# A change to a kernel

A Trainium2 kernel in raw Bass. Each change is traced through the code before it is run; then its result is given, and at the end why.

## The inputs

From the reference program:

~~~python
D_MODEL = 2048
BATCH = 1
SEQ = 256
DEPTH = 1
HEAD_DIM = 128
ROPE_FRAC_DIV = 4
ROPE_DIM = HEAD_DIM // ROPE_FRAC_DIV
ROPE_THETA = 500000.0
DSA_HEADS = 8
DSA_W = DSA_HEADS * HEAD_DIM
DSA_Q_RANK = 512
IDX_HEADS = 16
IDX_DIM = 64
IDX_ROPE_DIM = IDX_DIM // ROPE_FRAC_DIV
IDX_TOPK = 256
IDX_Q_BLOCK = 128
MOBA_HEADS = 8
MOBA_W = MOBA_HEADS * HEAD_DIM
MOBA_BLOCK = 256
MOBA_TOPK = 3
MOBA_Q_BLOCK = 32
MEM_LEN = 256
MEM_HEADS = 4
MEM_HEAD_DIM = 128
MEM_W = MEM_HEADS * MEM_HEAD_DIM
D_FF = 4 * D_MODEL
EPS = 1e-6
IN_SIZES = (DSA_Q_RANK, DSA_W, DSA_W, IDX_DIM, IDX_HEADS, MOBA_W, MOBA_W, MOBA_W, D_MODEL, D_MODEL)
IN_COLS = DSA_Q_RANK + 2 * DSA_W + IDX_DIM + IDX_HEADS + 3 * MOBA_W + 2 * D_MODEL
N_HEADS = D_MODEL // HEAD_DIM
N_FOX_HEADS = N_HEADS // 2
N_NSA_HEADS = N_HEADS - N_FOX_HEADS
NSA_GROUP = 4
NSA_KV_HEADS = N_NSA_HEADS // NSA_GROUP
D_MIX = (N_FOX_HEADS + N_NSA_HEADS) * HEAD_DIM
CMP_BLOCK = 32
CMP_STRIDE = 16
SLC_BLOCK = 64
SLC_TOPK = 16
def setup_inputs(seed=0):
    out = dict(first_inputs(seed))
    for name, value in second_inputs(seed + 1).items():
        if name != "x":
            out[name + "_2"] = value
    return out
def setup_inputs(seed=0):
    import zlib
    import numpy as np
    out = dict(_drawn_inputs(seed))
    spreads = {}
    factors = {'g_mix': 3.197,
     'g_cq': 4.022,
     'g_mem_q': 8.0,
     'g_mem_kv': 8.0,
     'g_ff': 2.864,
     'attn_norm_2': 4.362,
     'fox_q_norm_2': 8.0,
     'fox_k_norm_2': 8.0,
     'nsa_q_norm_2': 8.0,
     'cmp_k_norm_2': 8.0,
     'slc_k_norm_2': 8.0,
     'win_k_norm_2': 8.0,
     'cmp_pos_k_2': 30.991,
     'cmp_pos_v_2': 21.368,
     'ffn_norm_2': 4.322}
    for name, (base, spread) in spreads.items():
        noise = np.random.default_rng([zlib.crc32(name.encode()), seed]).standard_normal(out[name].shape)
        drawn = base * np.exp(spread * noise) if base else spread * noise
        out[name] = __import__('jax').numpy.asarray(drawn.astype(out[name].dtype))
    for name, factor in factors.items():
        out[name] = (out[name] * factor).astype(out[name].dtype)
    return out
~~~

## The kernel

This version passes the check below. Parts that the changes do not touch are left out, as marked.

~~~python
from contextlib import ExitStack
import numpy as np
import concourse.bass as bass
from concourse import mybir
F32 = mybir.dt.float32
F32R = mybir.dt.float32r
I32 = mybir.dt.int32
ALU = mybir.AluOpType
ACT = mybir.ActivationFunctionType
AX = mybir.AxisListType
P = 128
SEQ = 256
NT = SEQ // P
D = 2048
KT = D // P
CH = 512
HD = 128
EPS = 1e-6
NEG = -1e30
FAR = 1e33
TAKEN = -3.0e38
SCALE = HD ** -0.5
TOPK = min(256, SEQ // 4)
IDX_H, IDX_D = 16, 64
W_IDX_SCALE = IDX_H ** -0.5 * IDX_D ** -0.5
ROPE_HALF = 16
THETA = 500000.0
FF = 8192
FF2 = 5632
RING = 4
GROUP = 2 * CH
CMP_N, CMP_STRIDE, CMP_LEN = 15, 16, 32
NSA_HEADS, KV_HEADS = 8, 2
SLOPES = [2.0 ** (-8.0 * (h + 1) / NSA_HEADS) for h in range(NSA_HEADS)]
MAGIC = 12582912.0
TWO_PI = (6.28125, float(np.float32(2 * np.pi - 6.28125) - np.float32(2 * np.pi - 6.28125) % np.float32(2.0 ** -20)))
TWO_PI = TWO_PI + (2 * np.pi - TWO_PI[0] - TWO_PI[1],)
PI_IN = 3.1415925
CQ, KA, VA, KIDX, QB, KB, VB, GLA, GLB = 0, 512, 1536, 2560, 2640, 3664, 4688, 5712, 7760
QF, KF, VF, FG, QN, KC, KS, KW, GT = 0, 1024, 2048, 3072, 3080, 4104, 4616, 5128, 5640
NSA_SHARES = (6, 13, 12, 9, 9, 9)
VA_PART, VF_PART = 368, 352
G_ROWS = {"g_mix": 0, "g_mem_q": 16, "g_mem_kv": 32, "g_ff": 48, "attn_norm_2": 64, "ffn_norm_2": 80,
          "g_cq": 96, "fox_q_norm_2": 100, "fox_k_norm_2": 101, "nsa_q_norm_2": 102, "cmp_k_norm_2": 103,
          "slc_k_norm_2": 104, "win_k_norm_2": 105, "g_final": 106}
N_GROWS = 122
def gemm(w, row0, col0, kt, src, k0=0, width=CH, need=(), rows=False, step=(0, 0), cols2=None, kind="gemm", gk=2, **more):
    return dict(w=w, row0=row0, col0=col0, kt=kt, src=src, k0=k0, n=width, need=need, rows=rows, step=step,
                cols2=cols2, kind=kind, gk=gk, count=8 if kind == "cmp" else kt // gk, **more)
def groups_of(c):
    return [("G", dict(chunk=c, i=i)) for i in range(c["count"])]
def weave(c, side=(), start=1):
    main, side = groups_of(c), list(side)
    slots = len(main) - start + 1
    out, done = [], 0
    for i, item in enumerate(main):
        out.append(item)
        if i + 1 >= start:
            want = -(-len(side) * (i + 2 - start) // slots)
            out += side[done:want]
            done = want
    out += side[done:] + [("E", c)]
    return [x for item in out for x in (item if isinstance(item, list) else [item])]
def lead(c, steps, ahead=2):
    out = list(steps[:ahead])
    for i, item in enumerate(groups_of(c)):
        out += [item] + list(steps[ahead + i:ahead + i + 1])
    return out + [("E", c)]
def alternate(c1, c2):
    one, two = groups_of(c1), groups_of(c2)
    return one[:2] + [x for pair in zip(one[2:], two) for x in pair] + [("E", c1)] + two[-2:] + [("E", c2)]
def squares(m, c=None, of="x"):
    return ("Q", dict(of=of, m=m, rows=c or dict(r_fixed=0)))
def turn(src, col, to, k, rows, **more):
    return ("T", dict(src=src, col=col, to=to, k=k, rows=rows, **more))
def turns(c, to, k, **more):
    return [turn("stage", 2 * i * P, to, k + 2 * i, c, **more) for i in range(2)]
def filled(steps):
    return [(what["k"], what) for _, what in steps]
# ... lines 80 to 109 left out
def cut(steps, n, weights=None):
    weights = weights or [1] * n
    ends = [sum(weights[:i]) * len(steps) // sum(weights) for i in range(n + 1)]
    return [steps[a:b] for a, b in zip(ends, ends[1:])]
# ... lines 114 to 117 left out
    def w_in(col, ev, **more):
        return gemm("w_in", 0, col, KT, "A", ev=ev, rstd="h", **more)
    cq = gemm("w_in", 0, CQ, KT, "A", need=filled(xt), ev="cq", rstd="h", rows=True)
# ... lines 121 to 131 left out
    idx = w_in(VA + va_cut[2], "idx", width=KIDX + 80 - VA - va_cut[2], off=va_cut[2], rows=True)
# ... lines 133 to 191 left out
    def up(i, half, **more):
        return gemm("w_ff1", 0, (2 * i + half) * CH, KT, "A", ev="relu2", rstd="h", step=(0, 2 * CH), rows=True, **more)
# ... lines 194 to 222 left out
    def w_in2(col, ev, **more):
        return gemm("w_in_2", 0, col, KT, "A", ev=ev, rstd="h", **more)
# ... lines 225 to 253 left out
    for m, (name, col, i, gain, scale) in enumerate((("qf", QF, 0, "fox_q_norm_2", SCALE), ("kf", KF, 0, "fox_k_norm_2", None),
                                                     ("qf", QF, 1, "fox_q_norm_2", SCALE), ("kf", KF, 1, "fox_k_norm_2", None))):
# ... lines 256 to 270 left out
    def gate(i, **more):
        return gemm("w_gate_2", 0, i * CH, KT, "A", ev="silu", rstd="h", step=(0, CH), **more)
    def up2(i):
        return gemm("w_up_2", 0, i * CH, KT, "A", ev="glu", rstd="h", step=(0, CH), rows=True)
# ... lines 275 to 292 left out
COUNTS = "gcjurs"
def number(segments):
    n = dict.fromkeys(COUNTS, 0)
    groups, landed, out = [], [0] * RING, []
    def take(what, key):
        what[key], what["ref_" + key] = n[key], n[key]
        n[key] += 1
        return what
    sums = 0
    for items, reps in segments:
        start, mine, at = dict(n), [], len(groups)
        for kind, what in items:
# ... lines 305 to 320 left out
            if kind == "E" and what["rows"]:
                if what.get("ev") not in WHOLE:
                    n["r"] += 1
                    what["r"] = what["ref_r"] = n["r"]
                if what.get("ev") in STAGED:
                    take(what, "s")
            if "rows" in what and isinstance(what["rows"], dict):
                what["rows_r"] = what["rows"].get("r_fixed", what["rows"].get("ref_r"))
                what["rows_s"] = what["rows"].get("ref_s")
                what["rows_c"] = what["rows"].get("ref_c") if what["rows"].get("ev") in WHOLE else None
            if kind == "Q":
                sums += 1
            elif kind == "rstd":
                what["sums"] = sums
            if kind == "load_mem":
                what["after_j"] = what["after"]["ref_j"]
            mine.append(what)
        per = {k: n[k] - start[k] for k in COUNTS}
        if reps > 1:
            assert per["g"] % RING == per["c"] % 2 == per["j"] % 2 == per["s"] % 2 == 0
            seen = set()
            for what in mine:
                for k in COUNTS:
                    if "ref_" + k in what and (id(what), k) not in seen:
                        seen.add((id(what), k))
                        what["ref_" + k] += per[k] * (reps - 1)
            turn_groups = groups[at:]
            for t in range(1, reps):
                groups += [dict(x, landed=x["landed"] + t * per["g"] // RING * 16) for x in turn_groups]
            landed = [x + (reps - 1) * per["g"] // RING * 16 for x in landed]
            for k in COUNTS:
                n[k] += per[k] * (reps - 1)
        out.append((items, reps, per))
    return out, groups
WHOLE = {"plain", "glu", "addx"}
STAGED = {"cq", "rope", "ropei", "idx", "plain", "hnorm", "kv", "relu2"}
class Turn:
    def __init__(self, i=0, per=None):
        per = per or dict.fromkeys(COUNTS, 0)
        self.g, self.r, self.i = i * per["g"], i * per["r"], i
        self.lo = i * (per["g"] // RING)
        self.landed = i * (per["g"] // RING * 16)
        self.c2, self.j2 = i * (per["c"] // 2), i * (per["j"] // 2)
def wait(eng, sem, n, moved=0):
    if n > 0 or not isinstance(moved, int):
        assert n > 0
        eng.wait_ge(sem, n + moved)
def two_blocks(nc, a, out):
    segments, groups = number(plan())
    ctx = ExitStack()
    with ctx:
        def sb(name, shape, dt=F32):
            return ctx.enter_context(nc.sbuf_tensor(name, shape, dt))
        def sem(name):
            return ctx.enter_context(nc.semaphore(name))
# ... lines 376 to 380 left out
        whi, wlo = w_split[:, 0], w_split[:, 1]
        heads = sb("heads", [P, 12288])
        stage = sb("stage", [P, 2, NT, CH])
        s_sb = sb("s_sb", [P, 2, 512])
        pt_sb = sb("pt_sb", [P, 9 * P])
        scratch, act_junk = sb("scratch", [P, CH]), sb("act_junk", [P, CH])
# ... lines 387 to 404 left out
        bank = [ctx.enter_context(nc.psum_tensor(f"bank{i}", [P, 512], F32)) for i in range(8)]
        prod_bank, aux_bank, s_bank = bank[0:4], bank[4:6], bank[6:8]
        at = {}
        def small(name, n):
            at[name] = (at["_end"], at["_end"] + n) if "_end" in at else (0, n)
            at["_end"] = at[name][1]
            assert at["_end"] <= 512
# ... lines 412 to 416 left out
        def s_(name, lo=0, hi=None):
            b, e = at[name]
            return sm[:, b + lo:(e if hi is None else b + hi)]
        def part(name, off, *shape):
            n = int(np.prod(shape))
            v = heads[:, off:off + n]
            return v.rearrange("p (a b) -> p a b", a=shape[0]) if len(shape) == 2 else v
        qk = {"ka": part("ka", 0, 8, SEQ), "qa": part("qa", 2048, 8, SEQ), "kb": part("kb", 4096, 8, SEQ),
              "qb": part("qb", 6144, 8, SEQ), "qi": part("qi", 6144, 8, SEQ),
# ... lines 426 to 428 left out
              "qf": part("qf", 6144, 8, SEQ), "kf": part("kf", 8192, 8, SEQ)}
        val = {"va": part("va", 8192, NT, 1024), "vb": part("vb", 10240, NT, 1024), "vm": part("vm", 2048, NT, CH),
               "vs": part("vs", 4096, NT, 256), "vw": part("vw", 4608, NT, 256), "vf": part("vf", 10240, NT, 1024),
               "sa": part("sa", 0, NT, D), "sb": part("sb", 4096, NT, D), "mem": part("mem", 8192, NT, D), "x": xres}
        v_cmp = heads[0:64, 5184:5312]
        k_cmp = heads[0:64, 5312:5440]
        cmp_junk = heads[0:64, 5440:5568]
        cum_t = heads[0:8, 5568:5568 + SEQ]
        gain_rows = heads[:, 6144:6144 + D]
        blk = {"kc": act["B"][0].rearrange("p (l s m) -> p l s m", l=CMP_LEN, s=2), "vc": act["B"][1].rearrange("p (l s m) -> p l s m", l=CMP_LEN, s=2)}
        rel = s_sb
        x_landed = [sem(f"x_landed{m}") for m in range(4)]
        gmix_landed, small_landed, mem_landed, gain_landed = map(sem, ("gmix_landed", "small_landed", "mem_landed", "gain_landed"))
        w_landed = [sem(f"w_landed{i}") for i in range(RING)]
        hi_ready, lo_ready, group_done = sem("hi_ready"), sem("lo_ready"), sem("group_done")
        chunk_out = [sem("chunk_out0"), sem("chunk_out1")]
        aux_done = sem("aux_done")
        aux_out = [sem("aux_out0"), sem("aux_out1")]
        rows_ready = sem("rows_ready")
        scores_done, row_max_ready, exp_done, probs_ready = map(sem, ("scores_done", "row_max_ready", "exp_done", "probs_ready"))
        squared = sem("squared")
        scored = sem("scored")
        consts_ready, alibi_ready = sem("consts_ready"), sem("alibi_ready")
        angle_ready, sine_ready = sem("angle_ready"), sem("sine_ready")
        forget_in, forget_act, gate_act = sem("forget_in"), sem("forget_act"), sem("gate_act")
        dve_step, act_step, pool_step = sem("dve_step"), sem("act_step"), sem("pool_step")
        logs_ready = sem("logs_ready")
        rstd_ready, blocks_ready = sem("rstd_ready"), sem("blocks_ready")
        stored = sem("stored")
        def pt_of(unit, slot):
            return pt_sb[:, unit["u"] % 2 * 512:unit["u"] % 2 * 512 + 512] if unit["kind"] == "mem" else pt_sb[:, slot * 3 * P:(slot + 1) * 3 * P]
        def weights(c, i, turn):
            w = a[c["w"][i // 4] if c["kind"] == "cmp" else c["w"]]
            if c["kind"] == "cmp":
                return [((0, GROUP), w[0, 8 * (i % 4):8 * (i % 4) + 8].rearrange("l d e -> d l e"), "l")]
            size = c["gk"] * P
# ... lines 465 to 475 left out
        def walk(eng, visit, name):
            for items, reps, per in segments:
                if reps == 1:
                    for kind, what in items:
                        visit(kind, what, Turn())
                else:
                    with eng.Fori(0, reps) as i:
                        turn = Turn(i, per)
                        for kind, what in items:
                            visit(kind, what, turn)
        block = ctx.enter_context(nc.Block())
        @block.sync
        def _(sp):
            def load_x(m):
                sp.dma_start(xres[:, :, m * CH:(m + 1) * CH],
                             a["x"][0, :, m * CH:(m + 1) * CH].rearrange("(t p) c -> p t c", p=P)).then_inc(x_landed[m], 16)
            vectors = []
            for name, rows in (("g_cq", 4), ("g_mem_q", KT), ("g_mem_kv", KT), ("g_ff", KT), ("attn_norm_2", KT), ("ffn_norm_2", KT),
                               ("fox_q_norm_2", 1), ("fox_k_norm_2", 1), ("nsa_q_norm_2", 1), ("cmp_k_norm_2", 1), ("slc_k_norm_2", 1),
                               ("win_k_norm_2", 1), ("g_final", KT)):
                v = a[name].rearrange("(k p) -> k p", p=P) if name == "g_final" else a[name].rearrange("a (k p) -> (a k) p", p=P)
                vectors.append((g_rows[G_ROWS[name]:G_ROWS[name] + rows, :], v))
            for i, name in enumerate(("cmp_pos_k_2", "cmp_pos_v_2")):
                vectors.append((p_rows[32 * i:32 * i + 32, :], a[name][0]))
            vectors.append((posi[:, :], a["positions"].rearrange("a (t p) -> p (a t)", p=P)))
            vectors.append((s_("bias"), a["fox_forget_bias_2"][0].partition_broadcast(P)))
            assert len(vectors) == SMALL_LOADS
            def visit(kind, what, turn):
                if kind == "G":
                    g, s = what["g"], what["g"] % RING
                    if g >= RING:
                        wait(sp, lo_ready, g - RING + 1, turn.g)
                    c = what["chunk"]
                    for (lo, hi), src, mode in weights(c, what["i"], turn):
                        if mode == "l":
                            dst = raw[:, s, :].rearrange("p (l e) -> p l e", l=8)
                        else:
                            dst = raw[:, s, 0:c["gk"] * c["n"]].rearrange("p (k n) -> p k n", k=c["gk"])[:, :, lo:hi]
                            src = src.rearrange("(k p) n -> p k n", p=P)
                        sp.dma_start(dst, src).then_inc(w_landed[s], 16)
                    if g < 4:
                        load_x(g)
                    for dst, src in vectors[3 * (g - 3):3 * (g - 2)] if g >= 3 else ():
                        sp.dma_start(dst, src, allow_slow_non_contiguous=True).then_inc(small_landed, 16)
                elif kind == "load_mem":
                    j = what["after_j"]
                    wait(sp, aux_done, j + 1)
                    for t in range(NT):
                        sp.dma_start(val["mem"][:, t, :], a["mem"][0, t * P:(t + 1) * P, :]).then_inc(mem_landed, 16)
                elif kind == "load_gain":
                    sp.dma_start(gain_rows, a["g_final"].partition_broadcast(P)).then_inc(gain_landed, 16)
                elif kind == "store":
                    m, c = what["m"], what["rows_c"]
                    wait(sp, chunk_out[c % 2], c // 2 + 1)
                    for t in range(NT):
                        sp.dma_start(out[0, t * P:(t + 1) * P, m * CH:(m + 1) * CH], xres[:, t, m * CH:(m + 1) * CH]).then_inc(stored, 16)
            walk(sp, visit, "sp")
            sp.wait_ge(stored, 16 * NT * D // CH)
        @block.gpsimd
        def _(pool):
            n = [0]
            def step(ins):
                ins.then_inc(pool_step, 1)
                n[0] += 1
                pool.wait_ge(pool_step, n[0])
            step(nc.gpsimd.memset(ident[:, :], 0.0))
            nc.gpsimd.affine_select(out=ident[:, :], in_=ident[:, :], pattern=[[-1, P]], compare_op=ALU.not_equal, fill=1.0,
                                    base=0, channel_multiplier=1).then_inc(consts_ready, 1)
            step(nc.gpsimd.memset(causal[:, :], 0.0))
            for lo in (0, 2 * P):
                step(nc.gpsimd.affine_select(out=causal[:, lo:lo + P], in_=causal[:, lo:lo + P], pattern=[[-1, P]],
                                             compare_op=ALU.is_ge, fill=NEG, base=0, channel_multiplier=1))
            step(nc.gpsimd.memset(tri_ones[:, :], 1.0))
            step(nc.gpsimd.affine_select(out=tri_ones[:, 0:P], in_=tri_ones[:, 0:P], pattern=[[1, P]],
                                         compare_op=ALU.is_ge, fill=0.0, base=0, channel_multiplier=-1))
            freq = (np.float32(THETA) ** (-np.arange(ROPE_HALF, dtype=np.float32) * np.float32(2.0 / (2 * ROPE_HALF)))).astype(np.float32)
            for i in range(ROPE_HALF):
                ins = nc.gpsimd.memset(inv[:, i:i + 1], float(freq[i]))
            ins.then_inc(consts_ready, 1)
            def distances(part):
                if part == 0:
                    step(nc.gpsimd.iota(iota_i[:, 0:P], pattern=[[-1, P]], base=0, channel_multiplier=1))
                    step(nc.gpsimd.iota(iota_i[:, P:3 * P], pattern=[[-1, 2 * P]], base=P, channel_multiplier=1))
                elif part == 1:
                    step(nc.gpsimd.tensor_copy(dist, iota_i))
                elif part == 2:
                    for lo in (0, 2 * P):
                        step(nc.gpsimd.affine_select(out=dist[:, lo:lo + P], in_=dist[:, lo:lo + P], pattern=[[-1, P]],
                                                     compare_op=ALU.is_ge, fill=FAR, base=0, channel_multiplier=1))
                elif part == 3:
                    step(nc.gpsimd.iota(iota_i[:, 0:64], pattern=[[P, NT], [-CMP_STRIDE, 32]], base=-(CMP_LEN - 1), channel_multiplier=1))
                    step(nc.gpsimd.memset(misc[:, 3 * P:5 * P], FAR))
                elif part == 4:
                    step(nc.gpsimd.memset(misc[:, 5 * P:7 * P], 0.0))
                    for g in range(KV_HEADS):
                        step(nc.gpsimd.memset(seen_cmp[:, g, :, 32 * g:32 * g + 32], 1.0))
                elif part == 5:
                    for g in range(KV_HEADS):
                        step(nc.gpsimd.tensor_copy(dist_cmp[:, g, :, 32 * g:32 * g + 32], iota_i[:, 0:64].rearrange("p (t n) -> p t n", t=NT)))
                else:
                    v, fill = ((dist_cmp, FAR), (seen_cmp, 0.0))[part - 6]
                    for g in range(KV_HEADS):
                        v_g = v[:, g, :, 32 * g:32 * g + 32]
                        ins = nc.gpsimd.affine_select(out=v_g, in_=v_g, pattern=[[P, NT], [-CMP_STRIDE, 32]], compare_op=ALU.is_ge,
                                                      fill=fill, base=-(CMP_LEN - 1), channel_multiplier=1)
                        if part == 7 and g == KV_HEADS - 1:
                            ins.then_inc(alibi_ready, 1)
                        else:
                            step(ins)
            past = [0]
            def visit(kind, what, turn):
                if kind == "G":
                    past[0] = what["g"] + 1
                elif kind == "distances":
                    if what["part"] == 0:
                        wait(pool, lo_ready, past[0])
                        wait(pool, group_done, past[0])
                    distances(what["part"])
            walk(pool, visit, "pool")
        @block.scalar
        def _(act_e):
            act_e.dma_start(g_rows[0:KT, :], a["g_mix"].rearrange("a (k p) -> (a k) p", p=P)).then_inc(gmix_landed, 16)
            n, rstds, xs, sums = [0], [0], [0], [0]
            def step(ins):
                ins.then_inc(act_step, 1)
                n[0] += 1
                act_e.wait_ge(act_step, n[0])
            def round_group(g, turn):
                s, w = g % RING, groups[g]["width"]
                wait(act_e, w_landed[s], groups[g]["landed"], turn.landed)
                if g >= RING:
                    wait(act_e, group_done, g - RING + 1, turn.g)
                nc.scalar.activation(whi[:, s, 0:w], raw[:, s, 0:w], ACT.Copy).then_inc(hi_ready, 1)
            for g in range(RING - 1):
                round_group(g, Turn())
            def leave(c, turn):
                ev = c["ev"]
                if ev not in ("gate", "silu"):
                    return
                wait(act_e, group_done, c["end"], turn.g)
                wait(act_e, rstd_ready, rstds[0])
                if ev == "silu" and c["c"] >= 2:
                    wait(act_e, chunk_out[(c["c"] + 1) % 2], (c["c"] + 1) // 2, turn.c2)
                for t in range(NT):
                    src = prod_bank[c["c"] % 2 * 2 + t][:, :]
                    if ev == "gate":
                        ins = nc.scalar.activation(val[c["to"]][:, t, c["off"]:c["off"] + CH], src, ACT.Tanh, scale=s_("half_h", t, t + 1))
                    else:
                        ins = nc.scalar.activation(stage[:, 0, t, :], src, ACT.Silu, scale=s_("rstd_h", t, t + 1))
                ins.then_inc(chunk_out[c["c"] % 2], 1)
            def visit(kind, what, turn):
                if kind == "G":
                    if what["g"] + RING - 1 < len(groups):
                        round_group(what["g"] + RING - 1, turn)
                elif kind == "E":
                    leave(what, turn)
                elif kind == "gates":
                    act_e.wait_ge(forget_in, 1)
                    step(nc.scalar.activation(s_("e16"), s_("e16"), ACT.Exp, scale=-1.0))
                    nc.scalar.activation(s_("e16"), s_("e16"), ACT.Ln, bias=1.0).then_inc(forget_act, 1)
                    nc.scalar.activation(s_("gate"), s_("gate"), ACT.Tanh, scale=0.5).then_inc(gate_act, 1)
                elif kind == "rope":
                    act_e.wait_ge(angle_ready, 1)
                    nc.scalar.activation(s_("sin_in"), s_("sin_in"), ACT.Sin)
                    nc.scalar.activation(s_("red"), s_("red"), ACT.Sin).then_inc(sine_ready, 1)
                elif kind == "rstd":
                    rstds[0] += 1
                elif kind == "Q":
                    m = what["m"]
                    if what["of"] == "mem":
                        act_e.wait_ge(mem_landed, 16 * NT)
                    elif "r_fixed" in what["rows"]:
                        act_e.wait_ge(x_landed[m], 16)
                    else:
                        act_e.wait_ge(chunk_out[what["rows_c"] % 2], what["rows_c"] // 2 + 1)
                    if rstds[0]:
                        act_e.wait_ge(rstd_ready, rstds[0])
                    if sums[0]:
                        act_e.wait_ge(squared, sums[0])
                    for t in range(NT):
                        ins = nc.scalar.activation(act_junk[:, :], val[what["of"]][:, t, m * CH:(m + 1) * CH], ACT.Square,
                                                   accum_out=s_("ss", 4 * t + m, 4 * t + m + 1))
                        if t == 0:
                            step(ins)
                    ins.then_inc(squared, 1)
                    sums[0] += 1
                elif kind == "X":
                    x, j = xs[0], what["j"]
                    xs[0] += 1
                    act_e.wait_ge(aux_done, j + 1)
                    if x >= 2:
                        act_e.wait_ge(scored, x - 1)
                    nc.scalar.activation(rel[:, x % 2, :], aux_bank[j % 2][:, :], ACT.Relu).then_inc(aux_out[j % 2], 1)
                elif kind == "S":
                    u = what["u"]
                    act_e.wait_ge(row_max_ready, u + 1)
                    for t, (lo, hi) in enumerate(spans(what)):
                        v = s_sb[:, u % 2, lo:hi]
                        src = s_bank[u % 2][:, lo:hi] if what["kind"] == "mem" else v
                        total = None if what["kind"] == "cmp" else s_("rsum", u % 2 * 2 + t, u % 2 * 2 + t + 1)
                        ins = nc.scalar.activation(v, src, ACT.Exp, bias=s_("nmax", u % 2 * 2 + t, u % 2 * 2 + t + 1), scale=1.0, accum_out=total)
                    ins.then_inc(exp_done, 1)
            walk(act_e, visit, "act")
        @block.tensor
        def _(pe):
            buf_j, val_c, pt_j, seen, mem_units = {}, {}, {}, set(), []
            def aux_wait(j):
                if j not in seen:
                    seen.add(j)
                    pe.wait_ge(aux_out[j % 2], j // 2 + 1)
            def group(what, turn):
                c, i, g = what["chunk"], what["i"], what["g"]
                s, par = g % RING, c["c"] % 2
                if i == 0 and c["c"] >= 2:
                    wait(pe, chunk_out[par], c["c"] // 2, turn.c2)
                for j in what["need_j"]:
                    wait(pe, aux_out[j % 2], j // 2 + 1, turn.j2)
                wait(pe, lo_ready, g + 1, turn.g)
                hi, lo = act[c["src"]]
                if c["kind"] == "cmp":
                    pe.wait_ge(blocks_ready, i + 1)
                    for l in range(8):
                        lhs = blk["kc" if i < 4 else "vc"][:, 8 * (i % 4) + l].rearrange("p s m -> p (s m)")
                        o = prod_bank[par * 2 + i // 4][:, 0:2 * P].rearrange("p (s e) -> p s e", s=2)
                        ins = pe.matmul(o, lhs, w_split[:, :, s, l * P:(l + 1) * P], start=i % 4 == 0 and l == 0, stop=i % 4 == 3 and l == 7)
                    ins.then_inc(group_done, 1)
                    return
                for kk in range(c["gk"]):
                    k = c["gk"] * i + kk
                    rhs_hi, rhs_lo = (w[:, s, kk * c["n"]:(kk + 1) * c["n"]] for w in (whi, wlo))
                    for t in range(NT):
# ... lines 707 to 710 left out
                        ins = pe.matmul(o, lo[:, cols], rhs_hi, start=False, stop=k == c["kt"] - 1)
                ins.then_inc(group_done, 1)
            def visit(kind, what, turn):
                if kind == "init":
# ... lines 715 to 747 left out
                if j >= 2:
                    wait(pe, aux_out[j % 2], j // 2, turn.j2)
                if kind == "V":
                    first = what["which"] == 0
# ... lines 752 to 754 left out
                elif kind == "T":
# ... lines 756 to 760 left out
                    elif what["rows_c"] is not None:
                        c = what["rows_c"]
                        wait(pe, chunk_out[c % 2], c // 2 + 1, turn.c2)
                    else:
                        wait(pe, rows_ready, what["rows_r"], turn.r)
                    if what["src"] == "kcmp":
                        ins = pe.transpose(b[:, 0:64], k_cmp, ident[0:64, 0:64])
# ... lines 768 to 789 left out
                elif kind == "O":
                    for i, (unit, slot) in enumerate(zip(what["units"], what["slots"])):
                        aux_wait(pt_j[unit["u"]])
                        cc = val_c[unit["v"]]
                        if ("c", cc) not in seen:
                            seen.add(("c", cc))
                            pe.wait_ge(chunk_out[cc % 2], cc // 2 + 1)
                        last = i == len(what["units"]) - 1
                        if unit["kind"] == "cmp":
                            ins = pe.matmul(b[:, 0:SEQ], v_cmp, pt_of(unit, slot)[0:64, 0:SEQ], start=i == 0, stop=last)
                            continue
                        v, pt = val[unit["v"]], pt_of(unit, slot)
                        h = unit["kh"] * HD
                        pe.matmul(b[:, 0:SEQ], v[:, 0, h:h + HD], pt[:, 0:SEQ], start=i == 0, stop=False)
                        o, r = (b[:, 0:SEQ], pt[:, SEQ:2 * SEQ]) if unit["kind"] == "mem" else (b[:, P:SEQ], pt[:, SEQ:3 * P])
                        ins = pe.matmul(o, v[:, 1, h:h + HD], r, start=False, stop=last)
                elif kind == "C":
                    if what["which"] == 0:
                        pe.wait_ge(logs_ready, 1)
                        pe.matmul(b[0:8, 0:SEQ], s_("logf", 0, 8), tri_ones[:, :], start=True, stop=False)
                        ins = pe.matmul(b[0:8, P:SEQ], s_("logf", 8, 16), tri_ones[:, 0:P], start=False, stop=True)
                        buf_j["cum"] = j
                    else:
                        pe.matmul(b[:, 0:8], tri_ones[:, 0:P], s_("logf", 0, 8), start=True, stop=True)
                        pe.matmul(b[:, 8:16], tri_ones[:, P:2 * P], s_("logf", 0, 8), start=True, stop=False)
                        ins = pe.matmul(b[:, 8:16], tri_ones[:, 0:P], s_("logf", 8, 16), start=False, stop=True)
                ins.then_inc(aux_done, 1)
            walk(pe, visit, "pe")
        @block.vector
        def _(dve):
            n, base, xs, rests, seen = [0], [0], [0], [0], [-1]
            v_e = nc.vector
            def step(ins):
                ins.then_inc(dve_step, 1)
                n[0] += 1
                dve.wait_ge(dve_step, base[0] + n[0])
            def rsqrt(to, ss, m, dim):
                ms, y, t1 = s_("ms", 0, m), s_("y", 0, m), s_("t1", 0, m)
                step(v_e.tensor_scalar(ms, ss, 1.0 / dim, EPS, ALU.mult, ALU.add))
                step(v_e.tensor_scalar(newton_i[:, 0:m], ms.bitcast(I32), 1, None, ALU.logical_shift_right))
                step(v_e.tensor_scalar(y.bitcast(I32), newton_i[:, 0:m], -1.0, float(0x5F3759DF), ALU.mult, ALU.add))
                for i in range(3):
                    step(v_e.tensor_tensor(t1, y, y, ALU.mult))
                    step(v_e.scalar_tensor_tensor(t1, t1, -0.5, ms, ALU.mult, ALU.mult))
                    step(v_e.scalar_tensor_tensor(to if i == 2 else y, t1, 1.5, y, ALU.add, ALU.mult))
            def rest_to(last, turn):
                while rests[0] <= min(last, len(groups) - 1):
                    g = rests[0]
                    s, w = g % RING, groups[g]["width"]
                    wait(dve, hi_ready, g + 1, turn.g)
                    v_e.tensor_tensor(wlo[:, s, 0:w], raw[:, s, 0:w], whi[:, s, 0:w].bitcast(F32), ALU.subtract).then_inc(lo_ready, 1)
                    rests[0] += 1
            def ahead(more=0):
                rest_to(seen[0] + 3 + more, Turn())
            def rope(v, heads, half, tr, last):
                tmp = scratch[:, 0:NT * heads * 2 * half].rearrange("p (t h d) -> p t h d", t=NT, h=heads)
                shape = [P, NT, heads, half]
                v_e.tensor_tensor(tmp[:, :, :, 0:half], v[:, :, :, half:2 * half], tr[:, 1, :, 0:half].unsqueeze(2).broadcast_to(shape), ALU.mult)
                step(v_e.tensor_tensor(tmp[:, :, :, half:], v[:, :, :, 0:half], tr[:, 1, :, half:2 * half].unsqueeze(2).broadcast_to(shape), ALU.mult))
                rot = v[:, :, :, 0:2 * half]
                step(v_e.tensor_tensor(rot, rot, tr[:, 0].unsqueeze(2).broadcast_to([P, NT, heads, 2 * half]), ALU.mult))
                ins = v_e.tensor_tensor(rot, rot, tmp, ALU.add)
                if last is None:
                    step(ins)
                else:
                    ins.then_inc(last, 1)
            def head_norm(s, heads):
                for t in range(NT):
                    sq = scratch[:, 0:heads * HD]
                    v = stage[:, s, t, 0:heads * HD]
                    step(v_e.tensor_tensor(sq, v, v, ALU.mult))
                    step(v_e.tensor_reduce(s_("hss", heads * t, heads * t + heads), sq.rearrange("p (h d) -> p h d", h=heads), AX.X, ALU.add))
                ahead(2)
                rsqrt(s_("hrstd", 0, NT * heads), s_("hss", 0, NT * heads), NT * heads, HD)
                ahead(3)
                v = stage[:, s, :, 0:heads * HD].rearrange("p t (h d) -> p t h d", h=heads)
                r = s_("hrstd", 0, NT * heads).rearrange("p (t h) -> p t h", t=NT).unsqueeze(3).broadcast_to([P, NT, heads, HD])
                v_e.tensor_tensor(v, v, r, ALU.mult).then_inc(rows_ready, 1)
            def rope_tables():
                dve.wait_ge(small_landed, 16 * SMALL_LOADS)
                dve.wait_ge(consts_ready, 2)
                step(v_e.tensor_copy(s_("posf"), posi[:, :]))
                ang, k, red, half_in = s_("ang"), s_("turns"), s_("red"), s_("sin_in")
                for t in range(NT):
                    ins = v_e.tensor_scalar(ang[:, 16 * t:16 * t + 16], inv[:, :], s_("posf", t, t + 1), None, ALU.mult)
                step(ins)
                step(v_e.tensor_scalar(k, ang, 1.0 / (2 * np.pi), MAGIC, ALU.mult, ALU.add))
                step(v_e.tensor_scalar(k, k, MAGIC, None, ALU.subtract))
                step(v_e.scalar_tensor_tensor(red, k, -TWO_PI[0], ang, ALU.mult, ALU.add))
                for part_of in TWO_PI[1:]:
                    step(v_e.scalar_tensor_tensor(red, k, -part_of, red, ALU.mult, ALU.add))
                step(v_e.tensor_scalar(red, red, PI_IN, -PI_IN, ALU.min, ALU.max))
                v_e.tensor_scalar(half_in, red, 0.5, None, ALU.mult).then_inc(angle_ready, 1)
# ... lines 883 to 895 left out
            def leave(c, turn):
                ev, par = c["ev"], c["c"] % 2
                out_sem, out_n = chunk_out[par], c["c"] // 2 + 1
                b = [prod_bank[par * 2 + t][:, 0:c["n"]] for t in range(NT)]
                r = [s_("rstd_" + c["rstd"], t, t + 1) for t in range(NT)] if "rstd" in c else None
                if ev == "silu":
                    return
                if ev == "gate":
                    wait(dve, out_sem, out_n)
                    v = val[c["to"]][:, :, c["off"]:c["off"] + CH]
                    step(v_e.tensor_scalar(v, v, 0.5, 0.5, ALU.mult, ALU.add))
                    return
                wait(dve, group_done, c["end"], turn.g)
                s = c["s"] % 2 if "s" in c else None
                def scaled(dst, lo, hi, final=True):
                    for t in range(NT):
                        ins = v_e.tensor_scalar(dst[t], b[t][:, lo:hi], r[t], None, ALU.mult)
                    if final:
                        ins.then_inc(out_sem, 1)
                if ev in ("cq", "rope", "ropei", "idx", "plain", "hnorm"):
                    own = c["n"]
                    if ev == "idx":
                        own = IDX_D + IDX_H
                        scaled([val["va"][:, t, c["off"]:c["off"] + c["n"] - own] for t in range(NT)], 0, c["n"] - own, final=False)
                    scaled([stage[:, s, t, 0:own] for t in range(NT)], c["n"] - own, c["n"])
                    if ev != "plain":
                        ahead(1)
                        wait(dve, out_sem, out_n)
                    if ev == "cq":
                        for t in range(NT):
                            v = stage[:, s, t, :]
                            ins = v_e.tensor_tensor_reduce(scratch[:, :], v, v, 1.0, 0.0, ALU.mult, ALU.add, s_("ss_cq", t, t + 1))
                            if t == 0:
                                step(ins)
                        ins.then_inc(rows_ready, 1)
                        dve.wait_ge(rows_ready, c["r"])
                        rsqrt(s_("rstd_cq"), s_("ss_cq"), NT, CH)
                    elif ev == "rope":
                        rope(stage[:, s].rearrange("p t (h d) -> p t h d", h=4), 4, ROPE_HALF, trig, rows_ready)
                    elif ev == "ropei":
                        rope(stage[:, s].rearrange("p t (h d) -> p t h d", h=8), 8, ROPE_HALF // 2, trig8, rows_ready)
                    elif ev == "idx":
                        w = s_("w_idx").rearrange("p (t h) -> p t h", t=NT)
                        step(v_e.tensor_scalar(w, stage[:, s, :, IDX_D:IDX_D + IDX_H], W_IDX_SCALE, None, ALU.mult))
                        rope(stage[:, s, :, 0:IDX_D].unsqueeze(2), 1, ROPE_HALF // 2, trig8, None)
                        v_e.tensor_copy(stage[:, s, :, IDX_D:2 * IDX_D], stage[:, s, :, 0:IDX_D]).then_inc(rows_ready, 1)
                    elif ev == "hnorm":
                        head_norm(s, c["heads"])
                elif ev == "value":
                    scaled([val[c["to"]][:, t, c["off"]:c["off"] + c["n"]] for t in range(NT)], 0, c["n"])
                elif ev == "kv":
                    scaled([stage[:, s, t, 0:2 * HD] for t in range(NT)], 0, 2 * HD, final=False)
                    scaled([val[c["to"]][:, t, :] for t in range(NT)], 2 * HD, 4 * HD)
                    ahead(1)
                    wait(dve, out_sem, out_n)
                    head_norm(s, 2)
                elif ev == "ya":
                    for t in range(NT):
                        g = val["sa"][:, t, c["off"]:c["off"] + CH]
                        ins = v_e.tensor_tensor(g, b[t], g, ALU.mult)
                    ins.then_inc(out_sem, 1)
                elif ev == "yb":
                    for t in range(NT):
                        g = val["sb"][:, t, c["off"]:c["off"] + CH]
                        ins = v_e.tensor_tensor(g, b[t], g, ALU.mult)
                    ins.then_inc(out_sem, 1)
                    wait(dve, out_sem, out_n)
                    ga, gb = (val[x][:, :, c["off"]:c["off"] + CH] for x in ("sa", "sb"))
                    v_e.tensor_tensor(ga, ga, gb, ALU.add).then_inc(rows_ready, 1)
                elif ev == "addx":
                    for t in range(NT):
                        x = xres[:, t, c["off"]:c["off"] + CH]
                        ins = v_e.tensor_tensor(x, b[t], x, ALU.add)
                    ins.then_inc(out_sem, 1)
                elif ev == "relu2":
                    for t in range(NT):
                        ins = v_e.tensor_scalar(stage[:, s, t, :], b[t], r[t], 0.0, ALU.mult, ALU.max)
                    ins.then_inc(out_sem, 1)
                    wait(dve, out_sem, out_n, turn.c2)
                    v_e.tensor_tensor(stage[:, s], stage[:, s], stage[:, s], ALU.mult).then_inc(rows_ready, 1)
                elif ev == "glu":
                    wait(dve, chunk_out[(c["c"] + 1) % 2], (c["c"] + 1) // 2, turn.c2)
                    for t in range(NT):
                        ins = v_e.scalar_tensor_tensor(stage[:, 1, t, :], b[t], r[t], stage[:, 0, t, :], ALU.mult, ALU.mult)
                    ins.then_inc(out_sem, 1)
                elif ev == "cmp":
                    for bb, to in zip((prod_bank[par * 2], prod_bank[par * 2 + 1]), (k_cmp, v_cmp)):
# ... lines 983 to 985 left out
                        if to is k_cmp:
                            step(ins)
                    ins.then_inc(out_sem, 1)
                    ahead(1)
                    wait(dve, out_sem, out_n)
                    step(v_e.tensor_tensor_reduce(cmp_junk, k_cmp, k_cmp, 1.0, 0.0, ALU.mult, ALU.add, s_("hss", 0, 1)[0:64]))
                    rsqrt(s_("hrstd", 0, 1), s_("hss", 0, 1), 1, HD)
                    v_e.tensor_scalar(k_cmp, k_cmp, s_("hrstd", 0, 1)[0:64], None, ALU.mult).then_inc(rows_ready, 1)
                elif ev == "fg":
                    z, gt, w = s_("logit"), s_("gate"), c["n"] - 32
                    scaled([val["vf"][:, t, c["off"]:c["off"] + w] for t in range(NT)], 0, w, final=False)
                    for t in range(NT):
                        v_e.tensor_scalar(gt[:, 24 * t:24 * t + 24], b[t][:, w + 8:w + 32], r[t], None, ALU.mult)
                        ins = v_e.scalar_tensor_tensor(z[:, 8 * t:8 * t + 8], b[t][:, w:w + 8], r[t], s_("bias"), ALU.mult, ALU.add)
                    ins.then_inc(out_sem, 1)
                    wait(dve, out_sem, out_n)
                    v_e.scalar_tensor_tensor(s_("e16"), z, -1.0, z, ALU.mult, ALU.max).then_inc(forget_in, 1)
            def turned(what, turn):
# ... lines 1004 to 1033 left out
                if what.get("hgain"):
                    g = G_ROWS[what["hgain"]]
                    v_e.tensor_scalar(dst, src, gains[:, g:g + 1], scale, ALU.mult, ALU.mult).then_inc(done, 1)
                else:
                    v_e.tensor_scalar(dst, src, scale, None, ALU.mult).then_inc(done, 1)
            def biased(what):
                u, kind, h = what["u"], what["kind"], what["h"]
# ... lines 1041 to 1096 left out
            def visit(kind, what, turn):
# ... lines 1098 to 1106 left out
                elif kind == "twice":
                    m = what["m"]
                    cols = slice(m * CH, (m + 1) * CH)
                    dve.wait_ge(gain_landed, 16)
                    dve.wait_ge(chunk_out[what["rows_c"] % 2], what["rows_c"] // 2 + 1)
                    for t in range(NT):
                        step(v_e.tensor_tensor(scratch[:, :], xres[:, t, cols], gain_rows[:, cols], ALU.mult))
# ... lines 1114 to 1128 left out
                elif kind == "T":
                    wait(dve, aux_done, what["j"] + 1, turn.j2 * 2)
                    turned(what, turn)
                elif kind == "P":
# ... lines 1133 to 1176 left out
                elif kind == "rstd":
                    of, name = what["of"], what["name"]
                    ahead()
                    dve.wait_ge(squared, what["sums"])
                    ss = s_("ss2" if of == "x2" else "ss")
                    step(v_e.tensor_reduce(s_("rm", 0, 2), ss.rearrange("p (t m) -> p t m", t=NT), AX.X, ALU.add))
# ... lines 1183 to 1187 left out
                        step(v_e.tensor_tensor(s_("rstd_h"), s_("rstd_h"), s_("rstd_f"), ALU.mult))
                    if name == "h":
                        v_e.tensor_scalar(s_("half_h"), s_("rstd_h"), 0.5, None, ALU.mult).then_inc(rstd_ready, 1)
                    else:
                        v_e.memset(s_("t1", 0, 1), 0.0).then_inc(rstd_ready, 1)
                elif kind == "renorm":
                    ahead()
# ... lines 1195 to 1225 left out
SMALL_LOADS = 17
def spans(unit):
    if unit["kind"] == "cmp":
        return [(0, 64), (64, 128)]
    return [(0, SEQ), (SEQ, 2 * SEQ)] if unit["kind"] == "mem" else [(0, P), (P, 3 * P)]
def transposed(unit):
    if unit["kind"] == "cmp":
        return [(0, 64, 0), (64, 128, P)]
    if unit["kind"] == "mem":
        return [(0, P, 0), (2 * P, 3 * P, P), (P, 2 * P, 2 * P), (3 * P, 4 * P, 3 * P)]
    return [(0, P, 0), (P, 2 * P, P), (2 * P, 3 * P, 2 * P)]
_INS = ["x", "mem", "positions", "g_mix", "w_in", "g_cq", "w_uq", "w_iq", "w_dsa_o", "w_moba_o", "w_out", "g_mem_q", "g_mem_kv",
# ... lines 1238 to 1240 left out
def kernel(**inputs):
# ... lines 1242 to 1245 left out
    for name in _INS:
        v = np.ascontiguousarray(inputs[name])
        arrays["in_" + name] = v
        aps[name] = nc.dram_tensor("in_" + name, v.shape, mybir.dt.from_np(v.dtype), kind="ExternalInput").ap()
    out = nc.dram_tensor("out_y", (1, SEQ, D), F32, kind="ExternalOutput").ap()
# ... lines 1251 to 1254 left out
~~~

## The check

Each version is built for the chip and then run in the instruction-level simulator with its race detector on. The run must end, and the outputs must be finite and agree with the reference within bounds. A version can fail by a data race, a semaphore race, a deadlock, NaN or inf, wrong values, a read of memory that it has not written, or a refusal by the build. The simulator fills memory that was never written with NaN and refuses most reads of bytes that still belong to an earlier tile.

## Change 1, to the kernel above

~~~diff
--- before.py
+++ after.py
@@ -352,7 +352,7 @@
                 n[k] += per[k] * (reps - 1)
         out.append((items, reps, per))
     return out, groups
-WHOLE = {"plain", "glu", "addx"}
+WHOLE = {"plain", "glu", "addx", "hnorm", "kv"}
 STAGED = {"cq", "rope", "ropei", "idx", "plain", "hnorm", "kv", "relu2"}
 class Turn:
     def __init__(self, i=0, per=None):
@@ -446,7 +446,7 @@
         aux_out = [sem("aux_out0"), sem("aux_out1")]
         rows_ready = sem("rows_ready")
         scores_done, row_max_ready, exp_done, probs_ready = map(sem, ("scores_done", "row_max_ready", "exp_done", "probs_ready"))
-        squared = sem("squared")
+        squared, head_squared = sem("squared"), sem("head_squared")
         scored = sem("scored")
         consts_ready, alibi_ready = sem("consts_ready"), sem("alibi_ready")
         angle_ready, sine_ready = sem("angle_ready"), sem("sine_ready")
@@ -595,11 +595,27 @@
         @block.scalar
         def _(act_e):
             act_e.dma_start(g_rows[0:KT, :], a["g_mix"].rearrange("a (k p) -> (a k) p", p=P)).then_inc(gmix_landed, 16)
-            n, rstds, xs, sums = [0], [0], [0], [0]
+            n, rstds, xs, sums, normed = [0], [0], [0], [0], []
             def step(ins):
                 ins.then_inc(act_step, 1)
                 n[0] += 1
                 act_e.wait_ge(act_step, n[0])
+            def head_squares(c):
+                heads = c.get("heads", 2)
+                act_e.wait_ge(group_done, c["end"])
+                act_e.wait_ge(rstd_ready, rstds[0])
+                act_e.wait_ge(squared, sums[0])
+                if normed:
+                    act_e.wait_ge(head_squared, len(normed))
+                    act_e.wait_ge(chunk_out[normed[-1] % 2], normed[-1] // 2 + 1)
+                for t in range(NT):
+                    for h in range(heads):
+                        ins = nc.scalar.activation(act_junk[:, h * HD:(h + 1) * HD], prod_bank[c["c"] % 2 * 2 + t][:, h * HD:(h + 1) * HD], ACT.Square,
+                                                   scale=s_("rstd_h", t, t + 1), accum_out=s_("hss", heads * t + h, heads * t + h + 1))
+                    if t == 0:
+                        step(ins)
+                ins.then_inc(head_squared, 1)
+                normed.append(c["c"])
             def round_group(g, turn):
                 s, w = g % RING, groups[g]["width"]
                 wait(act_e, w_landed[s], groups[g]["landed"], turn.landed)
@@ -610,6 +626,8 @@
                 round_group(g, Turn())
             def leave(c, turn):
                 ev = c["ev"]
+                if ev in ("hnorm", "kv"):
+                    head_squares(c)
                 if ev not in ("gate", "silu"):
                     return
                 wait(act_e, group_done, c["end"], turn.g)
@@ -652,6 +670,8 @@
                         act_e.wait_ge(rstd_ready, rstds[0])
                     if sums[0]:
                         act_e.wait_ge(squared, sums[0])
+                    if normed:
+                        act_e.wait_ge(head_squared, len(normed))
                     for t in range(NT):
                         ins = nc.scalar.activation(act_junk[:, :], val[what["of"]][:, t, m * CH:(m + 1) * CH], ACT.Square,
                                                    accum_out=s_("ss", 4 * t + m, 4 * t + m + 1))
@@ -817,7 +837,7 @@
             walk(pe, visit, "pe")
         @block.vector
         def _(dve):
-            n, base, xs, rests, seen = [0], [0], [0], [0], [-1]
+            n, base, xs, rests, seen, normed = [0], [0], [0], [0], [-1], [0]
             v_e = nc.vector
             def step(ins):
                 ins.then_inc(dve_step, 1)
@@ -853,18 +873,21 @@
                     step(ins)
                 else:
                     ins.then_inc(last, 1)
-            def head_norm(s, heads):
+            def head_norm(c, heads, b, r):
+                ahead()
+                normed[0] += 1
+                dve.wait_ge(head_squared, normed[0])
+                rsqrt(s_("hrstd", 0, NT * heads), s_("hss", 0, NT * heads), NT * heads, HD)
+                ahead(1)
                 for t in range(NT):
-                    sq = scratch[:, 0:heads * HD]
-                    v = stage[:, s, t, 0:heads * HD]
-                    step(v_e.tensor_tensor(sq, v, v, ALU.mult))
-                    step(v_e.tensor_reduce(s_("hss", heads * t, heads * t + heads), sq.rearrange("p (h d) -> p h d", h=heads), AX.X, ALU.add))
-                ahead(2)
-                rsqrt(s_("hrstd", 0, NT * heads), s_("hss", 0, NT * heads), NT * heads, HD)
-                ahead(3)
-                v = stage[:, s, :, 0:heads * HD].rearrange("p t (h d) -> p t h d", h=heads)
-                r = s_("hrstd", 0, NT * heads).rearrange("p (t h) -> p t h", t=NT).unsqueeze(3).broadcast_to([P, NT, heads, HD])
-                v_e.tensor_tensor(v, v, r, ALU.mult).then_inc(rows_ready, 1)
+                    hr = s_("hrstd", heads * t, heads * (t + 1))
+                    ins = v_e.tensor_scalar(hr, hr, r[t], None, ALU.mult)
+                step(ins)
+                for t in range(NT):
+                    v, to = (x.rearrange("p (h d) -> p h d", h=heads) for x in (b[t][:, 0:heads * HD], stage[:, c["s"] % 2, t, 0:heads * HD]))
+                    hr = s_("hrstd", heads * t, heads * (t + 1)).unsqueeze(2).broadcast_to([P, heads, HD])
+                    ins = v_e.tensor_tensor(to, v, hr, ALU.mult)
+                ins.then_inc(chunk_out[c["c"] % 2], 1)
             def rope_tables():
                 dve.wait_ge(small_landed, 16 * SMALL_LOADS)
                 dve.wait_ge(consts_ready, 2)
@@ -912,7 +935,7 @@
                         ins = v_e.tensor_scalar(dst[t], b[t][:, lo:hi], r[t], None, ALU.mult)
                     if final:
                         ins.then_inc(out_sem, 1)
-                if ev in ("cq", "rope", "ropei", "idx", "plain", "hnorm"):
+                if ev in ("cq", "rope", "ropei", "idx", "plain"):
                     own = c["n"]
                     if ev == "idx":
                         own = IDX_D + IDX_H
@@ -939,16 +962,13 @@
                         step(v_e.tensor_scalar(w, stage[:, s, :, IDX_D:IDX_D + IDX_H], W_IDX_SCALE, None, ALU.mult))
                         rope(stage[:, s, :, 0:IDX_D].unsqueeze(2), 1, ROPE_HALF // 2, trig8, None)
                         v_e.tensor_copy(stage[:, s, :, IDX_D:2 * IDX_D], stage[:, s, :, 0:IDX_D]).then_inc(rows_ready, 1)
-                    elif ev == "hnorm":
-                        head_norm(s, c["heads"])
+                elif ev == "hnorm":
+                    head_norm(c, c["heads"], b, r)
                 elif ev == "value":
                     scaled([val[c["to"]][:, t, c["off"]:c["off"] + c["n"]] for t in range(NT)], 0, c["n"])
                 elif ev == "kv":
-                    scaled([stage[:, s, t, 0:2 * HD] for t in range(NT)], 0, 2 * HD, final=False)
-                    scaled([val[c["to"]][:, t, :] for t in range(NT)], 2 * HD, 4 * HD)
-                    ahead(1)
-                    wait(dve, out_sem, out_n)
-                    head_norm(s, 2)
+                    scaled([val[c["to"]][:, t, :] for t in range(NT)], 2 * HD, 4 * HD, final=False)
+                    head_norm(c, 2, b, r)
                 elif ev == "ya":
                     for t in range(NT):
                         g = val["sa"][:, t, c["off"]:c["off"] + CH]
~~~

### Trace

1. The hunks, in order.
   - `WHOLE` gains "hnorm" and "kv". This alters the numbering `r`, `rows_r` and `rows_c`.
   - A semaphore `head_squared` is added.
   - On ScalarE, `head_squares(c)` reads `prod_bank[c["c"] % 2 * 2 + t]` and `rstd_h`, and writes `act_junk` and `hss`. `leave` calls it for hnorm and kv.
   - The `Q` visit gains a wait on `head_squared`.
   - On VectorE, `head_norm` is rewritten. It waits on `head_squared`, computes `hrstd`, multiplies it by `r[t]`, reads PSUM, writes `stage` and increments `chunk_out`.
   - hnorm leaves the `scaled` list. kv keeps only the value half of `scaled`, with `final=False`, and then calls `head_norm`.

2. Numbering. Does `rows_ready` still count correctly? `if what.get("ev") not in WHOLE: n["r"] += 1` now skips hnorm and kv, and `head_norm` no longer increments `rows_ready`, so both sides drop together. Dependent transposes get `rows_c`, and TensorE runs `wait(pe, chunk_out[c % 2], c // 2 + 1, turn.c2)`. For such a chunk c that is `chunk_out[c % 2] >= c // 2 + 1`, which the last `tensor_tensor` of `head_norm` supplies. `STAGED` still holds both names, so `c["s"]` is still assigned. The lines 756-760 before that branch are left out.

3. The count of `chunk_out`. The old hnorm path incremented once in `scaled`; the new path increments once in `head_norm`. kv uses `final=False` and then increments once. No increment is doubled. The next chunk of that parity starts only after `wait(pe, chunk_out[par], c["c"] // 2, turn.c2)`, so c = 22 waits for 11 and the increments of one parity stay in order.

4. Deadlock. VectorE calls `ahead()`, then waits for `head_squared`.
   - ScalarE needs `group_done >= c["end"]`. Those groups need rests that VectorE issued before this E.
   - `ahead()` needs the rounding of group seen+3, which ScalarE issued at the last `G`, before its own E.
   - After the squares, `ahead(1)` needs group seen+4. Its `round_group` waits for `group_done` seen+1, which covers groups 0 to seen, all finished. The old path went as far as `ahead(3)`, so the new demand is smaller.
   - In `alternate`, two groups lie between the two E items, so ScalarE rounds seen+4 before its wait on the earlier chunk's `chunk_out`.

   No cycle appears on the printed lines.

5. `act_junk` and its writers. For t = 0 with four heads, four Squares write columns 0:128, 128:256, 256:384 and 384:512. `step(ins)` waits on the last of them before t = 1 reuses the columns; the PSUM page calls the ScalarE queue strict FIFO. Across calls, `act_e.wait_ge(head_squared, len(normed))` covers reuse, `squared` covers an earlier `Q`, and the new wait in `Q` covers the other direction.

6. `hss`. Chunk k+1 must not overwrite it while VectorE reads chunk k. The wait `chunk_out[normed[-1] % 2]` at `normed[-1] // 2 + 1` comes from the end of the earlier `head_norm`, after its `rsqrt`. Can the next Square overwrite `hss` during the `cmp` exit, which also uses it? With an ordinary following chunk of eight groups, the `cmp` exit issues rests only up to seen+4, while that chunk ends at seen+8. The later rests follow the `cmp` `rsqrt` on VectorE, so `group_done` of that chunk carries the order. The exact placement of the `cmp` chunk is left out.

7. `rstd_h`. ScalarE waits `rstd_ready >= rstds[0]`, and the producing VectorE instruction carries the increment after writing `half_h` from `rstd_h`. A later rewrite by VectorE comes after `head_norm` has waited on `head_squared`. The sums are of (rstd·x)², and the result is x·hrstd·rstd, which equals the old formula. `w_in2` sets `rstd="h"`, matching the hard-coded name for the chunks built through it.

8. Operands of `head_norm`. `tensor_tensor(to, v, hr)` has one PSUM input, one SBUF input broadcast to [128, heads, 128], and an SBUF output. That respects the one-PSUM-input rule of the Trainium skill's PSUM page. The `hrstd` scaling over t = 0, 1 ends in `step`, so the following read is covered. The `hss` slices reach 8 columns for heads = 4, the same as before.

9. PSUM banks for hnorm. ScalarE reads bank par·2+t; VectorE first touches that bank after `dve.wait_ge(head_squared, normed[0])`. The final Square carries that increment on the instruction itself. No overlap exists there, and TensorE reuse waits for `chunk_out`, which follows both readers.

10. PSUM banks for kv. VectorE runs `wait(dve, group_done, c["end"], turn.g)` and then at once `scaled([val[c["to"]][:, t, :] ...], 2 * HD, 4 * HD, final=False)`. These `tensor_scalar` instructions read `prod_bank[par * 2]` and `prod_bank[par * 2 + 1]`, columns 256:512, on 128 partitions. ScalarE waits for the same `group_done` value and runs Squares over columns 0:128 and 128:256 of the same two banks. Is there a line between them? The `head_squared` wait is inside `head_norm`, after `scaled`. ScalarE's waits on `rstd_ready` and `squared` concern older events, and `chunk_out` is that of the previous normed chunk. None orders this chunk's `scaled` against this chunk's Squares.

11. For par = 0, t = 0, both engines can be released by the same increment and read bank 0 together: ScalarE's first 128 columns against VectorE's 256. The Trainium skill's PSUM page counts this as a collision even though both only read and the columns are disjoint: ScalarE-read with VectorE-read on one bank and quadrant raises `PSUM_COLLISION` and returns wrong data. The old kv path had VectorE alone reading these banks, with the squares taken from `stage`. Disjoint columns therefore do not close the question, and the failure follows.

12. Remaining places. The kv `val` writes precede `head_norm` on VectorE and its `chunk_out` increment, which `O` waits on. `stage` is now written later, and its earlier transposes are seen through VectorE's `aux_done` waits at `T`. The removed `wait(dve, out_sem, out_n)` guarded reads of `stage` that no longer happen.

13. Weighing. Counts, deadlock order, `act_junk`, `hss` and values close on the printed lines. The kv exit leaves ScalarE and VectorE reading one PSUM bank with no order, and both are released by one `group_done` value. The remaining doubt is whether the detector reports two reads of a bank at disjoint columns. The forecast is a PSUM bank conflict in the first kv chunk.

Verdict before the run: it fails with a data race (chance of passing: 40 in 100).

### Result

The version failed with a data race.

~~~text
PsumBankConflict: PSUM bank conflict (core 0): Activation READ(bank2) and the earlier DVE READ(bank2) both use PSUM bank 2, partitions 0-31, and nothing orders them: the earlier instruction is DVE instruction #1485 and engine Activation is only synchronized with DVE instructions through #1478.
Prior Instruction I-14347 : DVE TensorScalarPtr wait:S[group_done]>=544 out=[dt.float32@heads_set+4096:[[12288, 128], [1, 256]]] in=[dt.float32@bank2_set+256:[[512, 128], [1, 256]], dt.float32@small_set+8:[[512, 128], [1, 1]]] op0=AluOpType.mult reverse0=False op1=AluOpType.bypass reverse1=False apply_transpose=False is_tensor_scalar_addr=False is_scalar_tensor_tensor=False is_tensor_tensor_scan=False negate_second_output=False 
Current Instruction I-2962 : ACT Activation wait:S[chunk_out1]>=46 out=[dt.float32@act_junk_set:[[512, 128], [1, 128]], dt.float32@small_set+66:[[512, 128], [1, 1]]] in=[dt.float32@bank2_set:[[512, 128], [1, 128]], 0, dt.float32@small_set+8:[[512, 128], [1, 1]], 0] func=ActivationFunctionType.Square 
~~~

## Trying a fix

Steps 10 and 11 found this. The DVE TensorScalarPtr behind group_done>=544 is kv's `scaled` into `vs` (heads+4096), reading bank2+256. The Activation, behind chunk_out1>=46, is `head_squares` reading bank2 from column 0. Bank 2 means par 1, where step 11 took par 0.

~~~diff
--- before.py
+++ after.py
@@ -968,4 +968,6 @@
                     scaled([val[c["to"]][:, t, c["off"]:c["off"] + c["n"]] for t in range(NT)], 0, c["n"])
                 elif ev == "kv":
+                    ahead()
+                    dve.wait_ge(head_squared, normed[0] + 1)
                     scaled([val[c["to"]][:, t, :] for t in range(NT)], 2 * HD, 4 * HD, final=False)
                     head_norm(c, 2, b, r)
~~~

The final Square of the chunk raises `head_squared`, so both banks are free of ScalarE before `scaled` reads them. `normed[0] + 1` is the count that `head_norm` then waits for again. `ahead()` still precedes the wait, so ScalarE and TensorE need nothing new from VectorE and no cycle arises. The hnorm exit already waits first. The remaining risk is a later fault hidden by this one, in `hss` or `stage`, whose neighbouring lines are partly left out. Chance of passing: 85 in 100.

The patched version passed the check.

The run confirms that VectorE's value read now follows the last Square; the patched version was not run on a chip. The patch cures the fault by a real wait. It gives up the overlap of kv's value copy with ScalarE's squares, which the same bank and quadrant do not allow; because it waits for the last Square, it also excludes the copy out of one bank beside the squares of the other, which the rule would allow. The wait inside `head_norm` is now redundant for kv; hnorm still needs it. The later fault that the try named as its remaining risk did not appear.

## Why change 1 failed

The deciding rule is in the PSUM page of the Trainium skill: ScalarE and VectorE accesses to one bank and quadrant need an order, even when both only read and the columns are disjoint. Before the change, VectorE alone read the banks of a kv chunk, and the squares came from `stage`.

The page measures such a pair of reads as `PSUM_COLLISION` with wrong data, so on a chip the error and wrong data are to be expected whenever the reads overlap.

The trace in hindsight. The forecast was right, and for the true cause. Step 10 decided it by finding that the `head_squared` wait follows `scaled` in the kv exit; step 11 applied the bank rule to reads.

The result settles the doubt in step 13: the checker does report two reads of one bank at disjoint columns. That this was the first kv chunk is likely but not shown, since the plan lines are left out.

Step 2 (lines before the `rows_c` branch) and step 6 (placement of the `cmp` chunk) rested partly on left-out lines. The patched version keeps both parts and passed.

To carry over. When a change gives a second engine an access to a PSUM bank, check that every read or write of the same bank and quadrant by another engine, disjoint columns included, is ordered before or after it by a wait, in each path that calls the shared helper.
